# A change to a kernel

A Trainium2 kernel in Tile. Each change is traced through the code before it is run; then its result is given, and at the end why.

## The inputs

From the reference program:

~~~python
D_MODEL = 1024
BATCH = 1
SEQ = 2048
DEPTH = 1
D_MIX = 2 * D_MODEL
D_ATT = D_MIX // 2
ATT_HEAD_DIM = 64
ATT_HEADS = D_ATT // ATT_HEAD_DIM
ATT_STEPS = 128
DILATIONS = (1, 4, 16)
D_SSM = D_MIX - D_ATT
SSM_HEAD_DIM = 64
SSM_HEADS = D_SSM // SSM_HEAD_DIM
SSM_GROUPS = 2
SSM_STATE = 128
CONV_WIDTH = 4
CHUNK = 128
D_CONV = D_SSM + 2 * SSM_GROUPS * SSM_STATE
D_IN_PROJ = 4 * D_ATT + D_SSM + D_CONV + SSM_HEADS
SPLITS = (D_ATT, 2 * D_ATT, 3 * D_ATT, 4 * D_ATT, 4 * D_ATT + D_SSM, 4 * D_ATT + D_SSM + D_CONV)
NORM_EPS = 1e-5
kernel_name = 'hybrid_dilated_attn_ssd_block'
_drawn_inputs = setup_inputs
def setup_inputs(seed: int = 0) -> dict:
    key = jax.random.key(seed)
    ks = jax.random.split(key, 14)
    beta = (8.0 * DEPTH) ** -0.25
    f32 = jnp.float32
    x = jax.random.normal(ks[0], (BATCH, SEQ, D_MODEL), f32)
    col_scale = np.ones((D_IN_PROJ,), np.float32)
    col_scale[2 * D_ATT:3 * D_ATT] = beta
    col_scale[4 * D_ATT + D_SSM:4 * D_ATT + 2 * D_SSM] = beta
    w_in = jax.random.normal(ks[1], (DEPTH, D_MODEL, D_IN_PROJ), f32) * (D_MODEL ** -0.5) * jnp.asarray(col_scale)
    conv_w = jax.random.normal(ks[2], (DEPTH, CONV_WIDTH, D_CONV), f32) * (CONV_WIDTH ** -0.5)
    conv_b = 0.02 * jax.random.normal(ks[3], (DEPTH, D_CONV), f32)
    dt0 = jnp.exp(jax.random.uniform(ks[4], (DEPTH, SSM_HEADS), f32, math.log(1e-3), math.log(1e-1)))
    dt_bias = dt0 + jnp.log(-jnp.expm1(-dt0))
    a_log = jnp.log(jax.random.uniform(ks[5], (DEPTH, SSM_HEADS), f32, 1.0, 16.0))
    d_skip = 1.0 + 0.1 * jax.random.normal(ks[6], (DEPTH, SSM_HEADS), f32)
    att_norm_g = 1.0 + 0.1 * jax.random.normal(ks[7], (DEPTH, D_ATT), f32)
    ssm_norm_g = 1.0 + 0.1 * jax.random.normal(ks[8], (DEPTH, D_SSM), f32)
    w_out = jax.random.normal(ks[9], (DEPTH, D_MIX, D_MODEL), f32) * (D_MIX ** -0.5) * beta
    ln_g = 1.0 + 0.1 * jax.random.normal(ks[10], (DEPTH, D_MODEL), f32)
    ln_b = 0.02 * jax.random.normal(ks[11], (DEPTH, D_MODEL), f32)
    return {'x': x, 'w_in': w_in, 'conv_w': conv_w, 'conv_b': conv_b, 'dt_bias': dt_bias,
            'a_log': a_log, 'd_skip': d_skip, 'att_norm_g': att_norm_g, 'ssm_norm_g': ssm_norm_g,
            'w_out': w_out, 'ln_g': ln_g, 'ln_b': ln_b}
def setup_inputs(seed=0):
    import zlib
    import numpy as np
    out = dict(_drawn_inputs(seed))
    spreads = {}
    factors = {'conv_b': 3.806, 'ln_b': 2.849, 'd_skip': 2.683}
    for name, (base, spread) in spreads.items():
        noise = np.random.default_rng([zlib.crc32(name.encode()), seed]).standard_normal(out[name].shape)
        drawn = base * np.exp(spread * noise) if base else spread * noise
        out[name] = __import__('jax').numpy.asarray(drawn.astype(out[name].dtype))
    for name, factor in factors.items():
        out[name] = (out[name] * factor).astype(out[name].dtype)
    return out
~~~

## The kernel

This version passes the check below. Parts that the changes do not touch are left out, as marked.

~~~python
from contextlib import ExitStack
import numpy as np
import concourse.bass as bass
import concourse.tile as tile
from concourse import mybir
from concourse._compat import with_exitstack
F32 = mybir.dt.float32
F32R = mybir.dt.float32r
AF = mybir.ActivationFunctionType
OP = mybir.AluOpType
PSUM = bass.MemoryType.PSUM
DRAM = bass.MemoryType.DRAM
S = 2048
D = 1024
NR = 16
NJ = 128
# ... lines 17 to 22 left out
def hybrid_layer(ctx, tc, xb, xc, w52, wv, wdt, convw, convb, dtb, alog, dskp, gcol, wout,
                 lng, lnb, tabs, cst, out):
    nc = tc.nc
    def dap(t, off, ap):
        return bass.AP(tensor=t.tensor, offset=t.offset + off, ap=ap)
    ORDER = [*range(8, 16), *range(8)]
    consts = ctx.enter_context(tc.tile_pool(name="consts", bufs=1))
    dram = ctx.enter_context(tc.tile_pool(name="scr", bufs=1, space=DRAM))
    def dtile(name, shape):
        return dram.tile(shape, F32, name=name, tag=name)
# ... lines 33 to 35 left out
    d_v = [dtile(f"d_v{d}", [16, 128, D]) for d in range(2)]
# ... lines 37 to 49 left out
    ident = consts.tile([128, 128], F32, name="ident")
    one = consts.tile([128, 1], F32, name="one")
# ... lines 52 to 56 left out
    with ExitStack() as c1:
        pp = c1.enter_context(tc.tile_pool(name="pp", bufs=5, space=PSUM))
        ss = c1.enter_context(tc.tile_pool(name="ss", bufs=3, space=PSUM))
        tp = c1.enter_context(tc.tile_pool(name="tp", bufs=1, reuse_waits="tile"))
        T = {}
        def home(nm, x, dt=F32R):
            return tp.tile([128, 4, 512], dt, name=f"T{nm}{x}")
        wp = c1.enter_context(tc.tile_pool(name="wp", bufs=1, reuse_waits="tile"))
        ev = c1.enter_context(tc.tile_pool(name="ev", bufs=6, reuse_waits="tile"))
        late = c1.enter_context(tc.tile_pool(name="late", bufs=1))
# ... lines 67 to 74 left out
        class Tokens:
# ... lines 76 to 98 left out
            def at(self, nm, s):
                return self.r["X"][s.start] if nm == "X" else self.r[nm][:, s]
# ... lines 101 to 133 left out
        def column_load(q, ct0, ct1, queue, part=False):
            def load(nm, ct, h):
                q[nm] = wp.tile([128, 4, 128], F32, name="wr", bufs=7)
                queue.dma_start(q[nm], w52[ct][:, 4 * h:4 * h + 4, :])
            def first():
                if not part:
                    q["S1"] = wp.tile([128, 4, 128], F32, name="wr", bufs=7)
                load("A11", ct0, 0)
            steps = [first, lambda: load("A12", ct0, 1), lambda: load("A22", ct1, 1)]
            return steps if part else steps + [lambda: load("A21", ct1, 0)]
        def wide_load(q, s, pool):
            def load(nm, queue, ks=(0, 1, 2, 3)):
                ci, kh = int(nm[1]) - 1, int(nm[2]) - 1
                if ks[0] == 0:
                    q[nm] = pool.tile([128, 4, 256], F32, name=nm) if nm != "A12" else wp.tile([128, 4, 256], F32, name="w4")
# ... lines 149 to 186 left out
        def column_reload(W, u, q):
            def step(i):
# ... lines 189 to 191 left out
                else:
                    nm = {0: "A11", 2: "A12", 5: "A22"}[i]
# ... lines 194 to 204 left out
        def products(W, fin, to=None):
            def mm(ps, i, start=True):
                w, (th, tl) = W[i], T[LEFT[i]]
                for k in range(4):
                    nc.tensor.matmul(ps, w[:, 0, k], th[:, k], start=start and k == 0, stop=False,
                                     skip_group_check=not start)
                    nc.tensor.matmul(ps, w[:, 0, k], tl[:, k], start=False, stop=False,
                                     skip_group_check=not start)
                    nc.tensor.matmul(ps, w[:, 1, k], th[:, k], start=False, stop=(k == 3),
                                     skip_group_check=not start)
# ... lines 215 to 221 left out
            pa, pd, pc, pb = [pp.tile([128, 512], F32, name="pp") for _ in range(4)]
# ... lines 223 to 244 left out
        def wide_products(W, fin, ramp=False, more=lambda nm: None):
            def mm(ps, i, start=True):
                w, (th, tl) = W[i], T[LEFT[i]]
                order = [(r, k) for r in range(4) for k in range(4)]
                if ramp and i < 4:
                    order.sort(key=lambda x: x[1])
                for r, k in order:
                    o, t = ps[r // 2][:, 256 * (r % 2):256 * (r % 2) + 256], slice(r * NJ, r * NJ + NJ)
                    for j in range(3):
                        nc.tensor.matmul(o, (th, tl)[j == 1][:, k, t], w[:, int(j == 2), k],
                                         start=start and r % 2 == k == j == 0, stop=(k == 3 and j == 2),
                                         skip_group_check=True)
                return ps
# ... lines 258 to 263 left out
            pa, pc = t[0::2], t[1::2]
            def first():
                p5.extend(both(mm(pc, 1)))
                more("T1")
                flush()
# ... lines 269 to 299 left out
        def steps_of(p, pool, wd):
# ... lines 301 to 313 left out
            def turn():
# ... lines 315 to 319 left out
                add = lambda o, a, b: nc.vector.tensor_tensor(o, a, b, op=OP.add)
# ... lines 321 to 330 left out
        def wout_load(pool, j):
            e, hf = j // 2, j % 2
# ... lines 333 to 374 left out
        def conv_steps(U, i):
            acc, out = {}, []
            def first(c):
                acc[c] = ss.tile([128, 512], F32, name="ss")
                nc.scalar.activation(acc[c], U[:, 4 * c:4 * c + 4, :].rearrange("p s j -> p (s j)"), AF.Copy,
                                     scale=cw[:, i, 0:1])
# ... lines 381 to 407 left out
        def decays(dp):
# ... lines 409 to 448 left out
            pc = ss.tile([128, 512], F32, name="ss")
# ... lines 450 to 452 left out
            cs = late.tile([128, 16, 16], F32, name="wdr")
# ... lines 454 to 459 left out
            for i in range(2):
                nc.tensor.transpose(pt2[:, i * 128:(i + 1) * 128],
                                    cs.rearrange("p n h -> p (n h)")[:, i * 128:(i + 1) * 128], ident)
            cst2 = dp.tile([128, 2, 128], F32, name="cst2")
            nc.vector.tensor_copy(cst2, pt2[:, 0:256].rearrange("p (i l) -> p i l", l=128))
            nc.sync.dma_start(dap(d_cs, 0, [[128, 128], [128 * 128, 2], [1, 128]]), cst2)
        def copy_v(s, b):
            o = (b % 4 * 512 + b // 4 * 16) * D + 512 * s
            nc.gpsimd.dma_start(dap(d_v[1], b * 128 * D + 512 * s, [[16 * D, 8], [D, 16], [1, 512]]),
                                dap(d_v[0], o, [[64 * D, 8], [D, 16], [1, 512]]))
# ... lines 470 to 479 left out
        def ssd_decay(A):
            n, g = A["n"], A["g"]
            A["csb"] = csb = sd.tile([128, 8, 128], F32, name="csb", bufs=1)
            nc.scalar.dma_start(csb, dap(d_cs, (n * 16 + g * 8) * 128, [[0, 128], [128, 8], [1, 128]]))
        def ssd1(A):
            n, g, xs, bc, csb = [A[k] for k in ("n", "g", "xs", "bc", "csb")]
            px = ss.tile([128, 512], F32, name="ss")
            for c in range(4):
                nc.tensor.transpose(px[:, c * 128:(c + 1) * 128], xs[:, c, :], ident)
# ... lines 489 to 491 left out
            nc.tensor.transpose(pb[:, 0:128], bc[:, 0, :], ident)
            nc.tensor.matmul(pb[:, 128:256], bc[:, 0, :], bc[:, 1, :], start=True, stop=True)
            if n < 15:
                A["bs"] = bs = [sd.tile([128, 128], F32R, name=f"bs{p}", bufs=b) for p, b in (("h", 2), ("l", 1))]
                nc.scalar.copy(bs[0], pb[:, 0:128])
# ... lines 497 to 499 left out
            for h in range(8):
                nc.scalar.activation(mt[:, h, :], csb[:, h, :], AF.Relu, scale=-1.0,
                                     bias=cs[:, n, 8 * g + h:8 * g + h + 1])
        def ssd2(A):
# ... lines 504 to 509 left out
            if n < 15:
                A["xds"] = xds = [sd.tile([128, 512], F32R, name=f"xde{p}") for p in "hl"]
                nc.scalar.copy(xds[0], A["xde"])
# ... lines 513 to 544 left out
        def ssd5(A):
            n, g, xd, zt = [A[k] for k in ("n", "g", "xd", "zt")]
            if n < 15:
                bs, xds = A["bs"], A["xds"]
                pst = ss.tile([128, 512], F32, name="ss")
                for i, (a, b) in enumerate(((0, 0), (0, 1), (1, 0))):
# ... lines 551 to 572 left out
        def ssd_plan():
            nonlocal sd, H
            cps.close()
            sd = c1.enter_context(tc.tile_pool(name="sd", bufs=1, side="right", reuse_waits="tile"))
# ... lines 577 to 579 left out
            for i, at in enumerate(spots):
                n0 = at - count[0]
# ... lines 582 to 592 left out
        def ask(m, n, queue):
# ... lines 594 to 596 left out
            if kind == "v":
                if n == 1 and ph == 1 and i == 1:
                    f = wide_load(Q.setdefault(m + 1, {}), i, vr)
                    for t, nm in ((0, "A11"), (0, "A21"), (1, "A22"), (1, "A12")):
                        after(t, lambda nm=nm: f(nm, queue))
# ... lines 602 to 606 left out
            for t, f in zip(times, column_load(Q.setdefault(m + n, {}), ct, ct + 1, queue, ph == 2)):
# ... lines 608 to 631 left out
        with tc.manual_schedule(engines={E.PE, E.DVE, E.Activation, E.Pool}):
# ... lines 633 to 658 left out
            nc.scalar.copy(wdr[:, :, 0:16], wdraw)
# ... lines 660 to 662 left out
            nc.sync.dma_start(ident, cst[:, 0:128])
# ... lines 664 to 674 left out
            cs = None
            een = late.tile([128, 15, 16], F32, name="een")
            dec = late.tile([128, 15, 16], F32, name="dec")
            first = [("S1", "A21", "A22", OP.add), ("T1r", (0, 1)), (1, "S1"), ("T1r", (2, 3)), ("T1",),
                     ("S1", "S1", "A11"), ("T2r", (0, 1)), (3, "S1"), ("T2r", (2, 3))]
            for t, fs in enumerate((first, [("T2",)], [("B22",), ("A12", "A12", "S1"), ("T3r",), (4, "A12")],
# ... lines 681 to 689 left out
            for m, (ph, (kind, i)) in enumerate(jobs):
                p = ph % 2
                if m + 1 < len(jobs):
                    prepare(m)
                    if jobs[m + 1][0] != ph:
                        tok = Tokens(jobs[m + 1][0] % 2)
                        for t, nm in ((0, "R12"), (1, "R11"), (3, "R22"), (5, "R21")):
                            after(t, lambda nm=nm, k=tok: k.load(nm, nc.gpsimd))
# ... lines 698 to 702 left out
                if kind == "v":
# ... lines 704 to 711 left out
                    more = lambda nm, m=m, dt=dt: [dt[0](n) for n in MORE.get(m, {}).get(nm, ())]
# ... lines 713 to 749 left out
    with ExitStack() as c2:
        qk = [c2.enter_context(tc.tile_pool(name=f"qk{i}", bufs=1, side="right", reuse_waits="tile")) for i in range(2)]
        stp = c2.enter_context(tc.tile_pool(name="stp", bufs=2, side="right", reuse_waits="tile"))
        cm_ = c2.enter_context(tc.tile_pool(name="cm", bufs=1, side="right", reuse_waits="tile"))
        psN = c2.enter_context(tc.tile_pool(name="psN", bufs=1, space=PSUM, reuse_waits="tile"))
        io = c2.enter_context(tc.tile_pool(name="io", bufs=1, reuse_waits="tile"))
        psS = c2.enter_context(tc.tile_pool(name="psS", bufs=4, space=PSUM, reuse_waits="tile"))
        psT = c2.enter_context(tc.tile_pool(name="psT", bufs=2, space=PSUM, reuse_waits="tile"))
# ... lines 758 to 764 stand in the diff
            t = qk[A["pr"] % 2].tile([128, NR, NJ], F32, name=x)
            nc.gpsimd.dma_start(f2(t), (d_q if x == "q" else d_k)[A["pr"]])
            A[x] = {0: t} if x == "q" else t
        def load_tab(A, d, queue=nc.sync):
            pr = A["pr"]
# ... lines 770 to 784 stand in the diff
                c = kh * 16 + blk
            elif d == 1:
                c = 64 + blk // 4 * 16 + kh * 4 + blk % 4
            else:
                c = 128 + kh * 16 + blk
            return A["st"][:, c:c + 1]
        def first(d, qd, b):
            return d == 0 or qd == 0 and (d == 1 or b == 0)
        def permute(A, d):
            src, t = A["q"][0], io.tile([128, 16, 128], F32, name="ex", bufs=3)
            A["q"][d] = t
            for i in range(4):
                if d == 1:
                    for a in range(2):
                        nc.gpsimd.tensor_copy(
                            t.rearrange("p (n b) (a s j) -> p b a n s j", b=4, a=2, s=4)[:, i, a],
                            src.rearrange("p (b s) (n a j) -> p b a n s j", b=4, n=4, a=2)[:, i, a])
                else:
                    nc.gpsimd.tensor_copy(
# ... lines 804 to 833 stand in the diff
                    t = tab[:, h, 0:128] if cs.stop - cs.start == 128 else tab[:, h, 128:320]
                    nc.vector.tensor_tensor_reduce(P[:, h, cs], sp[h][:, cs], t, -0.125, 3.0e38, OP.add, OP.min,
                                                   accum_out=stat(A, 0, d, h, blk))
            return P
        def exponentials(A, d, qd, half, P, h):
            for i in range(2):
                blk, cs = 4 * qd + 2 * i + half, cols(d, qd, half, i)
                p = P[:, h, cs]
                nc.scalar.activation(p, p, AF.Exp, bias=stat(A, 0, d, h, blk), scale=-1.0,
                                     accum_out=stat(A, 1, d, h, blk))
        def warm(A):
            ps = psT.tile([128, 512], F32, name="T")
            x = A["k"]
            for n in range(2):
                nc.tensor.matmul(ps, x[:, 0, :], x[:, 4:8, :].rearrange("p r j -> p (r j)"), start=True, stop=True)
        def transposes(d, qd, half, P):
# ... lines 850 to 867 stand in the diff
            if half == 0:
# ... lines 869 to 875 stand in the diff
                nc.tensor.matmul(o, l, r, start=start, stop=True, skip_group_check=True)
            for i in range(2):
                m = at(2 * i + half)
                if first(d, qd, 2 * i + half):
                    for h in range(2):
                        mm(out(i, h, 0, 128), v[:, m, 64 * h:64 * h + 64], pt[:, h, i], half == 0)
# ... lines 882 to 898 stand in the diff
                    if d == 0:
                        copy = nc.vector.tensor_copy if i else nc.scalar.copy
                        copy(f2(num[:, 4 * qd + 2 * i:4 * qd + 2 * i + 2, :]), nm)
                    elif d == 1:
                        o = num.rearrange("p (b s) (n a j) -> p n b a s j", b=4, a=2, j=16)[:, qd, 2 * i:2 * i + 2]
                        nc.scalar.copy(o, nm.rearrange("p (b a s j) -> p b a s j", b=2, a=2, s=4))
                    else:
                        j = 8 * (4 * qd + 2 * i)
                        nc.scalar.copy(num[:, :, j:j + 16].rearrange("p r (n j) -> p n r j", j=4),
                                       nm.rearrange("p (n r j) -> p n r j", r=16, j=4))
        def statistics(A, part):
            pr, st, dst = A["pr"], A["st"], d_st[A["pr"]]
            w = (128, 64)[part]
            ps = psT.tile([128, 512], F32, name="T")
            nc.tensor.transpose(ps[0:w, 0:128], st[:, 128 * part:128 * part + w], ident)
            t = cm_.tile([128, 128], F32, name="sT", bufs=1)
            rows, j = ((slice(64, 128), 16), (slice(0, 64), 4))[part]
            if part == 0:
                nc.scalar.copy(t[0:64], ps[0:64, 0:128])
            nc.scalar.copy(t[rows].rearrange("p (r a j) -> p a r j", a=2, j=j),
                           ps[rows, 0:128].rearrange("p (a r j) -> p a r j", a=2, j=j))
            if part == 0:
                nc.sync.dma_start(dap(dst, 0, [[128, 64], [1, 128]]), t[0:64])
                for n in range(4):
                    nc.sync.dma_start(dap(dst, 4 * S + 32 * n, [[512, 16], [128, 4], [1, 32]]),
                                      t[64 + 16 * n:80 + 16 * n].rearrange("b (s j) -> b s j", j=32))
            else:
                for kh in range(4):
                    nc.sync.dma_start(dap(dst, (8 + kh) * S, [[8, 16], [128, 16], [1, 8]]),
                                      t[16 * kh:16 * kh + 16].rearrange("b (r j) -> b r j", j=8))
        def gather(A):
            cm = A["cm"] = cm_.tile([128, 3, 2, 32], F32, name="cm")
            (nc.gpsimd if A["pr"] == 7 else nc.sync).dma_start(cm, dap(d_st[A["pr"]], 0, [[32, 128], [2 * S, 6], [1, 32]]))
        def weights(A, part):
            m_, s_ = A["cm"][:, :, 0], A["cm"][:, :, 1]
            eng = nc.vector if A["pr"] == 7 else nc.gpsimd
            if part == 0:
                mm = A["mm"] = cm_.tile([128, 32], F32, name="mm")
                nc.vector.tensor_tensor(mm, m_[:, 0], m_[:, 1], op=OP.min)
                nc.vector.tensor_tensor(mm, mm, m_[:, 2], op=OP.min)
                eng.tensor_tensor(m_, mm[:, None, :].to_broadcast([128, 3, 32]), m_, op=OP.subtract)
            mm = A["mm"]
            if part == 1:
                nc.scalar.activation(m_, m_, AF.Exp)
                eng.tensor_tensor(s_, s_, m_, op=OP.mult)
                eng.tensor_tensor(mm, s_[:, 0], s_[:, 1], op=OP.add)
                eng.tensor_tensor(mm, mm, s_[:, 2], op=OP.add)
            if part == 2:
                nc.vector.reciprocal(mm, mm)
                eng.tensor_tensor(m_, m_, mm[:, None, :].to_broadcast([128, 3, 32]), op=OP.mult)
                nc.sync.dma_start(dap(d_wd[A["pr"]], 0, [[32, 128], [2 * S, 3], [1, 32]]), m_)
        def broadcast(A, d):
            wb = A["w", d] = cm_.tile([128, NR, NJ], F32, name="wb", bufs=3)
            if d and A["pr"] < 7:
                nc.vector.memset(wb[:, 0, 0:1], 0.0)
            for h in range(2):
                nc.sync.dma_start(f2(wb[64 * h:64 * h + 64]), dap(d_wd[A["pr"]], (d * 2 + h) * S, [[0, 64], [1, S]]))
        def load_z(A):
            A["zt"] = cm_.tile([128, NR, NJ], F32, name="wb", bufs=3)
            nc.sync.dma_start(f2(A["zt"]), d_za[A["pr"]])
        def keep_u(A, queue):
            queue.dma_start(dap(d_ua, A["pr"] * 128, [[7 * 128, 128], [128 * 7 * 128, 16], [1, 128]]),
                            A["u"].rearrange("p (n t) -> p n t", t=128))
        def combine(A, k):
# ... lines 963 to 967 left out
            if k in (0, 1, 3):
# ... lines 969 to 971 left out
                wb = A["wb"] = A.pop(("w", d))
                eng.tensor_tensor(wb, A["num"][d], wb, op=OP.mult)
                if k == 0:
                    A["acc"] = wb
            elif k < 5:
                eng.tensor_tensor(A["wb"], A["wb"], A["acc"], op=OP.add)
                A["acc"] = A["wb"]
            elif last:
                for i in range(4):
                    u7.append(io.tile([128, 2, 2, 128], F32, name="PT", bufs=4).rearrange("p a b t -> p (a b) t"))
                    eng.tensor_tensor(u7[i].rearrange("p n (r j) -> p r n j", j=8), pv(A["acc"])[:, :, 4 * i:4 * i + 4],
                                      pv(zt7)[:, :, 4 * i:4 * i + 4], op=OP.mult)
            else:
                zt = A["zt"]
                u = f2(cm_.tile([128, NR, NJ], F32, name="wb", bufs=3))
                eng.tensor_tensor(pu(u), pv(A["acc"]), pv(zt), op=OP.mult)
                A["u"] = u
        ring = {"ex": (io, 3), "v": (io, 3), "vs": (io, 3), "num": (cm_, 6), "wb": (cm_, 3)}
# ... lines 990 to 994 left out
        def load_w(e, hf, name=None, queue=nc.gpsimd):
            if name:
                W[e] = big(name).rearrange("p (a c) -> p a c", a=2)
            s = slice(0, D) if hf is None else slice(hf * 512, hf * 512 + 512)
            queue.dma_start(W[e][:, :, s], d_wo[e][:, :, s])
        def row():
            return f2(io.tile([128, 2, 512], F32, name="P", bufs=3))
        def part(t, a):
            return t[:, a * D:a * D + D].rearrange("p (c t) -> p c t", t=128)
        def fetch_raw(n, br, u=None):
            u = raw[n, br] = (row() if u is None else u).rearrange("p (c t) -> p c t", t=128)
            queue = nc.gpsimd if (n, br) in ((0, 0), (1, 0)) else nc.sync
            if br:
                for g in range(2):
                    queue.dma_start(u[:, 4 * g:4 * g + 4], d_us[g][n])
            else:
                queue.dma_start(u[:, 0:7], d_ua[n])
        def split(n, br, cs=slice(0, 8), parts=(0, 1)):
# ... lines 1013 to 1015 left out
            if not br and cs.stop == 8:
                nc.vector.tensor_copy(u[:, 7, :], u7[n // 4][:, n % 4])
            if 0 in parts:
                nc.scalar.copy(part(t, 0)[:, cs], u[:, cs])
            if 1 in parts:
                (nc.gpsimd if (n, br) == (0, 1) else nc.vector).tensor_tensor(
                    part(t, 1)[:, cs], u[:, cs], part(t, 0)[:, cs].bitcast(F32), op=OP.subtract)
        def squares(n, br):
# ... lines 1024 to 1026 left out
            sr[n, br] = f2(io.tile([128, 2, 128], F32, name=tbs[0], bufs=1))[:, 0:128]
            nc.vector.tensor_reduce(sr[n, br], u.rearrange("p c t -> p t c"), axis=mybir.AxisListType.X, op=OP.add)
        def residual(n):
            o = O[n] = os_[n // 2][:, n % 2 * D:n % 2 * D + D] if n < 4 else O.pop(n - 4)
# ... lines 1031 to 1034 left out
        banks = [("S", psS), ("S", psS), ("S", psS), ("S", psS), ("T", psT), ("T", psT)]
        pns = ["N0", "N1"]
        def product(n, br, hf):
            t = SP[n, br]
            uh, ul = part(t, 0), part(t, 1)
            s = slice(hf * 512, hf * 512 + 512)
# ... lines 1041 to 1048 left out
            if hf:
# ... lines 1050 to 1055 left out
            nc.scalar.activation(r, pn[:, 0:1], AF.Sqrt, bias=epst, scale=1.0 / D)
            nc.vector.reciprocal(r, r)
            return ps
        def add(n, br, hf, ps):
            r, o = small[:, 8 * n + br:8 * n + br + 1], O[n][:, hf * 512:hf * 512 + 512]
            nc.vector.scalar_tensor_tensor(o, ps, r, o, op0=OP.mult, op1=OP.add)
        def norm(n):
            o = O[n]
            stt = small[:, 128 + 12 * (n % 2):140 + 12 * (n % 2)].rearrange("p (h c) -> p h c", h=2)
            for hf in range(2):
                nc.vector.bn_stats(stt[:, hf], o[:, hf * 512:hf * 512 + 512])
# ... lines 1067 to 1071 left out
            rows = out[n * 128:(n + 1) * 128]
            if n == 15:
                for s in (slice(0, 512), slice(512, D)):
# ... lines 1075 to 1077 left out
                    nc.sync.dma_start(rows[:, s], o[:, s])
                return
            nc.vector.tensor_scalar(o, o, mv[:, 0:1], sd_, op0=OP.subtract, op1=OP.mult)
            nc.gpsimd.tensor_tensor(o, o, lg, op=OP.mult)
            nc.gpsimd.tensor_tensor(o, o, lb, op=OP.add)
            nc.sync.dma_start(rows, o)
        O = {}
# ... lines 1085 to 1094 stand in the diff
        E = mybir.EngineType
        with tc.manual_schedule(engines={E.PE, E.DVE, E.Activation, E.Pool, E.SP}):
            for i in range(len(todo) + TA + 1):
                if i < len(todo):
                    pr, d, qd, half = todo[i]
                    if i == 0:
                        pairs[0] = load_pair(0)
                        load_tab(pairs[0], 0, nc.gpsimd)
                        load_x(pairs[0], "q")
                        load_x(pairs[0], "k")
# ... lines 1105 to 1113 stand in the diff
                    P = pts[i] = scores(pairs[pr], d, qd, half)
                    unit = lambda h, A=pairs[pr], u=(d, qd, half), P=P: exponentials(A, *u, P, h)
                    unit(0)
                    split_ = i > TA and todo[i - TA - 1][1] == 0 and todo[i - TA - 1][3] == 1
                    if not split_:
                        unit(1)
                    if i < 4:
                        warm(pairs[0])
                if 0 <= i - TA < len(todo):
                    pr, d, qd, half = todo[i - TA]
                    pts[i - TA] = transposes(d, qd, half, pts[i - TA])
                if i > TA:
                    pr, d, qd, half = todo[i - TA - 1]
                    values(pairs[pr], d, qd, half, pts.pop(i - TA - 1))
                    if i < len(todo) and split_:
                        unit(1)
                    if (d, qd, half) == (1, 3, 1):
                        statistics(pairs[pr], 0)
                    if (d, qd, half) == (2, 3, 1):
                        if pr < 7:
                            load_tab(pairs[pr + 1], 1)
# ... lines 1135 to 1151 stand in the diff
                    if pr and at in ((0, 3, 0), (1, 0, 1), (1, 2, 0)):
                        broadcast(pairs[pr - 1], d + (at == (1, 2, 0)))
                    if pr < 7 and at == (1, 1, 1):
                        load_tab(pairs[pr + 1], 0)
                    if pr and at == (2, 0, 0):
                        load_z(pairs[pr - 1])
                    if pr == 7 and at in ((2, 0, 1), (2, 1, 0)):
                        split(0, 1, slice(4 * qd, 4 * qd + 4), (0,))
                    if pr == 7 and at == (2, 1, 0):
                        split(0, 1, parts=(1,))
                    if at in STEPS:
                        k, x, nx, *dd = STEPS[at]
                        if pr and k is not None:
# ... lines 1165 to 1179 stand in the diff
                    if at == (1, 2, 0):
                        X = big("ex", F32)
                        for j in range(2):
                            fetch_raw(j, 1, X[:, j * D:j * D + D])
        with tc.manual_schedule(engines={E.PE, E.DVE, E.Activation, E.Pool}):
            A = pairs[7]
            small = stp.tile([128, 192], F32, name="st")
            os_.append(X)
            free.append(big("ex"))
# ... lines 1189 to 1194 left out
            items = [(4 * j + k, hf) for j in range(2) for k, hf in
                     ((0, 0), (1, 0), (2, 0), (0, 1), (1, 1), (2, 1), (3, 0), (3, 1))]
            items += [(k, hf) for k in range(8, 32) for hf in range(2)]
# ... lines 1198 to 1200 left out
            for i, (k, hf) in enumerate(items):
                n, br = ops[k]
                ps = product(n, br, hf)
                adds.append((n, br, hf, ps))
                if i == 2:
# ... lines 1206 to 1211 left out
                    load_w(0, 0, "num")
# ... lines 1213 to 1218 left out
                if br == 0 and hf:
                    norm(n)
                if i in splits:
# ... lines 1222 to 1230 left out
                    if i == 0:
                        keep_u(pairs[6], nc.scalar)
# ... lines 1233 to 1238 left out
                if i == 3:
                    fetch_raw(0, 0)
                    for j in range(2, 4):
                        scaled(j)
                    for j in range(3, 6):
                        combine(A, j)
# ... lines 1245 to 1252 stand in the diff
                        load_w(e, 1)
                    lgb = big("wb", F32)
                    lg, lb = lgb[:, 0:D], lgb[:, D:2 * D]
                    nc.sync.dma_start(lg, dap(lng, 0, [[0, 128], [1, D]]))
                    nc.sync.dma_start(lb, dap(lnb, 0, [[0, 128], [1, D]]))
                    split(0, 0)
# ... lines 1259 to 1262 left out
def _tables():
# ... lines 1264 to 1266 left out
    def fill(lo, qpos, kpos, dil):
        steps = qpos - kpos
        ok = (steps >= 0) & (steps <= 128)
        for h in range(16):
            t[h, :, lo:lo + steps.shape[1]] = np.where(ok, np.float32(-8.0) * slopes[h] * (steps * dil).astype(np.float32),
                                                       np.float32(-8.0 * BIG))
    fill(0, p[:, None], p[None, :], 16)
    c = np.arange(192)
    for lo, dil, within, kw in ((128, 4, 4 * (p % 16) + p % 64 // 16, 16 * (p % 64 // 16) + 4 * (p % 4) + p % 16 // 4),
                                (448, 1, 16 * (p % 4) + np.array(RR)[p % 64 // 4],
# ... lines 1277 to 1283 stand in the diff
    c = np.zeros((128, 256), np.float32)
    p = np.arange(128)
    tl = 16 * (p % 8) + np.array(RR)[p // 8]
    c[:, 0:128] = np.eye(128)
    c[:, 128:256] = tl[:, None] <= tl[None, :]
    return c
def _arrays(x, w_in, conv_w, conv_b, dt_bias, a_log, d_skip, att_norm_g, ssm_norm_g, w_out, ln_g, ln_b):
    A = {}
# ... lines 1292 to 1300 left out
    A["convb"] = conv_b[0].reshape(12, 128).T
    A["dtb"] = np.broadcast_to(dt_bias[0], (128, 16))
    A["alog"] = np.broadcast_to(a_log[0], (128, 16))
    A["dskp"] = np.repeat(d_skip[0].reshape(8, 2).T, 64, axis=0)
    A["gcol"] = np.concatenate([att_norm_g[0], ssm_norm_g[0]]).reshape(16, 128).T
# ... lines 1306 to 1311 left out
def kernel(**inputs):
# ... lines 1313 to 1316 left out
    args = [nc.dram_tensor(n, a.shape, mybir.dt.from_np(a.dtype), kind="ExternalInput").ap()
            for n, a in arrays.items()]
    args.append(nc.dram_tensor("out_0_dram", (S, D), F32, kind="ExternalOutput").ap())
# ... lines 1320 to 1324 left out
~~~

## The check

Each version is built for the chip and then run in the instruction-level simulator with its race detector on. The run must end, and the outputs must be finite and agree with the reference within bounds. A version can fail by a data race, a semaphore race, a deadlock, NaN or inf, wrong values, a read of memory that it has not written, or a refusal by the build. The simulator fills memory that was never written with NaN and refuses most reads of bytes that still belong to an earlier tile. Tile gives a tile its slot at its first write; tiles of one tag take their slots in the order in which the code first writes them, while other ready work may be reordered; a deadlock over slots is found when the kernel is built.

## Change 1, to the kernel above

~~~diff
--- before.py
+++ after.py
@@ -758,7 +758,7 @@
         f2 = lambda a: a.rearrange("p r j -> p (r j)")
         f4 = lambda a: a.rearrange("p a b j -> p (a b j)")
         def load_pair(pr):
-            A = {"pr": pr, "num": [], "tab": {}, "v": {}, "vs": {}}
+            A = {"pr": pr, "num": [], "tab": {}, "v": {}}
             A["st"] = stp.tile([128, 192], F32, name="st")
             return A
         def load_x(A, x):
@@ -770,15 +770,14 @@
             tb = A["tab"][d] = io.tile([128, 2, (128, 320, 320)[d]], F32, name=f"tb{d}", bufs=1)
             c0 = (0, 128, 448)[d]
             queue.dma_start(tb, tabs[2 * pr:2 * pr + 2, :, c0:c0 + tb.shape[2]].rearrange("h p c -> p h c"))
-        def load_v(A, x, d, queue=nc.gpsimd):
-            o, t, c0 = int(x == "vs"), io.tile([128, 16, 128], F32, name=x, bufs=3), A["pr"] * 128
-            A[x][d] = t
+        def load_v(A, d, queue=nc.gpsimd):
+            t, c0 = io.tile([128, 16, 128], F32, name="v", bufs=3), A["pr"] * 128
+            A["v"][d] = t
             if d == 0:
                 for j in range(4):
-                    nc.gpsimd.dma_start(t[j:128:4], dap(d_v[0], j * D + c0, [[64 * D, 32], [4 * D, 16], [1, 128]]))
+                    queue.dma_start(t[j:128:4], dap(d_v[0], j * D + c0, [[64 * D, 32], [4 * D, 16], [1, 128]]))
             else:
-                queue.dma_start(t[:, 0:16 - o], dap(d_v[d % 2], 64 * o * D + c0,
-                                                        [[D, 128], [128 * D, 16 - o], [1, 128]]))
+                queue.dma_start(t, dap(d_v[d % 2], c0, [[D, 128], [128 * D, 16], [1, 128]]))
         def stat(A, k, d, h, blk):
             kh = 2 * k + h
             if d == 0:
@@ -804,30 +803,31 @@
                         t.rearrange("p n (a r j) -> p n a r j", a=2, j=4)[:, 4 * i:4 * i + 4],
                         src.rearrange("p r (n a j) -> p n a r j", a=2, j=4)[:, 4 * i:4 * i + 4])
         def cols(d, qd, half, i):
-            w = 128 if first(d, qd, 2 * i + half) else 192
-            return slice(384 - w, 384) if i else slice(0, w)
+            return slice(192 * i, 192 * i + (128 if first(d, qd, 2 * i + half) else 192))
         def keys(A, d, qd, bq, h, a):
             k, f = A["k"][64 * h:64 * h + 64], first(d, qd, bq)
             if d == 0:
-                return k[:, 4 * qd + bq, :]
+                return [(0, 128, k[:, 4 * qd + bq, :])]
             w = 16 if d == 1 else 4
             j = 2 * w * (qd if d == 1 else 4 * qd + bq)
-            lo, hi = (j, j + 2 * w) if f else (j + w * (a - 2), j + w * (a + 1))
-            k = k[:, 4 * bq:4 * bq + 4, lo:hi] if d == 1 else k[:, :, lo:hi]
-            return k.rearrange("p r (c j) -> p c r j", j=4)
+            parts = [(0, j, j + 2 * w)] if f else [(0, j, j + 2 * w), (128, j - w, j)] if a else [(0, j - 2 * w, j + w)]
+            at = lambda lo, hi: k[:, 4 * bq:4 * bq + 4, lo:hi] if d == 1 else k[:, :, lo:hi]
+            return [(c, c + 64 * (hi - lo) // w, at(lo, hi).rearrange("p r (c j) -> p c r j", j=4)) for c, lo, hi in parts]
         def scores(A, d, qd, half):
             P = io.tile([128, 2, 512], F32, name="P", bufs=3)
             tab = A["tab"][d]
             sp = [psS.tile([128, 512], F32, name="S") for h in range(2)]
             for i in range(2):
-                blk, cs = 4 * qd + 2 * i + half, cols(d, qd, half, i)
-                for h in range(2):
-                    for a in range(2):
-                        o, kv = sp[h][64 * a:64 * a + 64, cs], keys(A, d, qd, 2 * i + half, h, a)
-                        if d:
-                            o = o.rearrange("p (c r j) -> p c r j", r=kv.shape[2], j=4)
-                        nc.tensor.matmul(o, A["q"][d][64 * h:64 * h + 64, blk, 64 * a:64 * a + 64], kv,
-                                         start=True, stop=True)
+                blk = 4 * qd + 2 * i + half
+                for n in range(2):
+                    for h in range(2):
+                        for a in range(2):
+                            for c0, c1, kv in keys(A, d, qd, 2 * i + half, h, a)[n:n + 1]:
+                                o = sp[h][64 * a:64 * a + 64, 192 * i + c0:192 * i + c1]
+                                if d:
+                                    o = o.rearrange("p (c r j) -> p c r j", r=kv.shape[2], j=4)
+                                nc.tensor.matmul(o, A["q"][d][64 * h:64 * h + 64, blk, 64 * a:64 * a + 64], kv,
+                                                 start=True, stop=True)
             for h in range(2):
                 for i in range(2):
                     blk, cs = 4 * qd + 2 * i + half, cols(d, qd, half, i)
@@ -850,18 +850,21 @@
             tp = psT.tile([128, 2, 2, 128], F32, name="T")
             for h in range(2):
                 for i in range(2):
-                    nc.tensor.transpose(tp[:, h, i], P[:, h, 256 * i:256 * i + 128], ident)
+                    nc.tensor.transpose(tp[:, h, i], P[:, h, 192 * i:192 * i + 128], ident)
             pt = io.tile([128, 2, 2, 128], F32, name="PT", bufs=4)
             nc.vector.tensor_copy(pt, tp)
-            new = [i for i in range(2) if not first(d, qd, 2 * i + half)]
-            if not new:
+            new = slice(int(first(d, qd, half)), 2 - int(first(d, qd, 2 + half)))
+            if new.start >= new.stop:
                 return pt, None
-            tc_ = psT.tile([128, 2, 2, 128], F32, name="T")
+            tc_ = psT.tile([128, 2, 2, 64], F32, name="T")
             for h in range(2):
-                nc.tensor.transpose(tc_[:, 0, h], P[:, h, 128:256], ident)
-            pc = io.tile([128, 2, 128], F32, name="PC", bufs=2)
-            rows = slice(64 * new[0], 128)
-            nc.vector.tensor_copy(pc[rows], tc_[rows, 0])
+                for i in range(new.start, new.stop):
+                    for a in range(2):
+                        r = slice(64 * a, 64 * a + 64)
+                        nc.tensor.matmul(tc_[r, h, i], P[r, h, 192 * i + 128:192 * i + 192], ident[r, r],
+                                         start=True, stop=True)
+            pc = io.tile([128, 2, 2, 64], F32, name="PC", bufs=2)
+            nc.vector.tensor_copy(pc[:, :, new], tc_[:, :, new])
             return pt, pc
         def values(A, d, qd, half, pts):
             pt, pc = pts
@@ -869,7 +872,7 @@
                 if qd == 0:
                     A["num"].append(cm_.tile([128, NR, NJ], F32, name="num", bufs=6))
                 A["N"] = [psN.tile([128, 512], F32, name=f"N{i}") for i in range(2)]
-            num, v, vs = A["num"][d], A["v"][d], A["vs"].get(d)
+            num, v = A["num"][d], A["v"][d]
             at = lambda bq: 4 * bq + qd if d == 1 else 4 * qd + bq
             out = lambda i, h, lo, hi: A["N"][i][64 * h:64 * h + 64, 128 * half + lo:128 * half + hi]
             def mm(o, l, r, start):
@@ -882,17 +885,16 @@
                     continue
                 for a in range(2):
                     for h in range(2):
-                        w = (v, vs)[a != i][:, m - (a == i == 0 or a != i), 64 * h:64 * h + 64]
-                        mm(out(i, h, 64 * a, 64 * a + 64), w, pt[:, h, i, 64 * a:64 * a + 64], half == 0 and a == 0)
-            for a in range(2):
-                for i in range(2):
-                    m, rows = at(2 * i + half), slice(64 * i, 64 * i + 64)
+                        mm(out(i, h, 64 * a, 64 * a + 64), v[:, m - 1 + a, 64 * h:64 * h + 64],
+                           pt[:, h, i, 64 * a:64 * a + 64], half == 0 and a == 0)
+            for b in range(2):
+                for a in range(2):
+                    i, rows = a ^ b, slice(64 * a, 64 * a + 64)
                     if first(d, qd, 2 * i + half):
                         continue
                     for h in range(2):
-                        w = v[rows, m - i] if a == i else vs[rows, m - 2 * i]
-                        mm(out(i, h, 64 * a, 64 * a + 64), w[:, 64 * h:64 * h + 64],
-                           pc[rows, h, 64 * a:64 * a + 64], False)
+                        mm(out(i, h, 64 * a, 64 * a + 64), v[rows, at(2 * i + half) - a, 64 * h:64 * h + 64],
+                           pc[rows, h, i], False)
             if half == 1:
                 for i in range(2):
                     nm = A["N"][i][:, 0:256]
@@ -1085,10 +1087,10 @@
         pairs = {}
         STEPS = {(1, 0, 0): (0, "q", 1),
                  (1, 1, 0): (1, "k", 1), (1, 2, 0): (2, "v", 1, 0), (1, 3, 0): (3, None, 0), (2, 0, 0): (None, "v", 1, 1),
-                 (2, 1, 0): (4, "vs", 1, 1), (2, 2, 0): (5, None, 0)}
-        LOADS = {(1, 0, 0): ((8, None, "k_0"),), (1, 1, 0): ((9, None, "q_0"),), (1, 2, 0): ((11, None, "vs"),),
-                 (1, 3, 0): ((12, 0, "q_1"), (13, 0, "v")), (2, 1, 0): ((10, None, "ex"),),
-                 (2, 2, 0): ((14, 0, "v"), (15, 0, "vs"))}
+                 (2, 1, 0): (4, None, 0), (2, 2, 0): (5, None, 0)}
+        LOADS = {(5, 2, 1, 0): ((8, None, "vs"),), (6, 0, 1, 0): ((9, None, "vs"),), (6, 2, 1, 0): ((10, None, "vs"),),
+                 (7, 1, 0, 0): ((11, None, "k_0"),), (7, 1, 1, 0): ((12, None, "q_0"),), (7, 1, 3, 0): ((13, None, "q_1"),),
+                 (7, 2, 0, 0): ((14, 0, "v"),), (7, 2, 1, 0): ((15, 0, "v"),), (7, 2, 2, 0): ((2, 0, "ex"),)}
         todo = [(pr, d, qd, half) for pr in range(8) for d in range(3) for qd in range(4) for half in range(2)]
         pts = {}
         TA = 2
@@ -1105,9 +1107,7 @@
                         for k in range(3):
                             if k:
                                 load_tab(pairs[0], k, nc.gpsimd)
-                            load_v(pairs[0], "v", k)
-                            if k:
-                                load_v(pairs[0], "vs", k)
+                            load_v(pairs[0], k)
                         permute(pairs[0], 1)
                     if (d, qd, half) == (0, 0, 0):
                         permute(pairs[pr], 2)
@@ -1135,17 +1135,16 @@
                         statistics(pairs[pr], 1)
                         gather(pairs[pr])
                         if pr == 7:
-                            for e in range(12, 16):
+                            for e in (14, 15):
                                 load_w(e, 1)
                     at = d, qd, half
                     if at == (0, 0, 0) and pr < 7:
                         pairs[pr + 1] = load_pair(pr + 1)
                     if at == (0, 0, 0) and pr:
-                        load_v(pairs[pr], "v", 2, nc.sync)
-                        load_v(pairs[pr], "vs", 2, nc.sync)
+                        load_v(pairs[pr], 2, nc.sync)
                     if pr and at == (0, 2, 0):
                         load_tab(pairs[pr], 2)
-                    if pr > 1 and at == (1, 0, 0):
+                    if pr > 1 and at == (0, 0, 1):
                         keep_u(pairs[pr - 2], nc.sync)
                     if pr and at in ((0, 2, 0), (0, 2, 1), (0, 3, 0)):
                         weights(pairs[pr - 1], 2 * qd + half - 4)
@@ -1165,15 +1164,16 @@
                             combine(pairs[pr - 1], k)
                         if x and pr + nx < 8 and (pr or nx):
                             if dd:
-                                load_v(pairs[pr + nx], x, dd[0])
+                                load_v(pairs[pr + nx], dd[0])
                             else:
                                 load_x(pairs[pr + nx], x)
                     if at == (2, 2, 0) and pr < 7:
                         permute(pairs[pr + 1], 1)
+                    if not half:
+                        for e, hf, name in LOADS.get((pr, d, qd, 0), ()):
+                            load_w(e, hf, name)
                     if pr < 7:
                         continue
-                    for e, hf, name in LOADS.get(at, ()):
-                        load_w(e, hf, name)
                     if at == (2, 0, 0):
                         zt7 = cm_.tile([128, NR, NJ], F32, name="num", bufs=6)
                         free += [big("num"), big("num")]
@@ -1245,8 +1245,9 @@
                         if j < 5:
                             add(*adds.pop(0))
                 if i == 4:
-                    for e, name in enumerate(("num", "vs", "v", "wb", "num", "wb", "num")):
-                        load_w(1 + e, 0, name)
+                    for e, name in enumerate(("num", None, "v", "wb", "num", "wb", "num")):
+                        if name:
+                            load_w(1 + e, 0, name)
                         if e == 2:
                             fetch_raw(1, 0)
                     for e in range(8):
@@ -1277,7 +1278,7 @@
                                  16 * (p % 4) + np.array(RR)[p % 64 // 4])):
         q = 64 * (p // 64) + within
         fill(lo, q[:, None], 64 * (p // 64)[None, :] + kw[None, :], dil)
-        k = 64 * (p[:, None] // 64 + c[None, :] // 64 - 2) + kw[c % 64][None, :]
+        k = 64 * (p[:, None] // 64 + (c[None, :] // 64 + p[:, None] // 64) % 3 - 2) + kw[c % 64][None, :]
         fill(lo + 128, q[:, None], k, dil)
     return t
 def _consts():
~~~

### Trace

1. Hunks in order.
- `load_pair`, `load_v`: the shifted `vs` copy is dropped; `v` loads all 16 blocks.
- `cols`, `keys`, `scores`: block i sits at `192*i`; the `a=1` keys are split into own (columns 0:128) and previous (128:192); psS "S".
- `transposes`: `P` offsets `192*i`; the tail chunk is transposed by 64×64 matmuls into `tc_` (psT "T", [128,2,2,64]); `pc` has a new shape.
- `values`: new `v` indices, loop `i = a ^ b`; psN N0, N1.
- `STEPS`, `LOADS`: weights move to tags vs, k_0, q_0, q_1, v, ex, keyed by pair.
- Prologue and the loads at (0,0,0): no `vs`. Second halves only for e = 14, 15. `keep_u` moves earlier.
- Tail: `W[2]` half 0 is no longer loaded at `i == 4`.
- `_tables`: key chunks rotate for rows 64 to 127.

2. Does the table match `keys`? Chunks are 64 keys, counted from the block's first chunk as 0. For `a=0`, `(0, j-2w, j+w)` gives chunks -2, -1, 0; the table gives `0 + (cc+0)%3 - 2` = -2, -1, 0. For `a=1`, `(0, j, j+2w)` gives 0, 1 and `(128, j-w, j)` gives -1; the table gives `1 + (cc+1)%3 - 2` = 0, 1, -1. Widths `64*(hi-lo)//w` are 192, 128, 64. They agree, and all 192 columns are written on both row halves before `tensor_tensor_reduce` reads `cs`.

3. Does the second `start=True` in `scores` spoil the first part? The Trainium skill ("PSUM — Partial Sum Buffer") states that a first matmul clears the written-bits of its bank and quadrants, not the data. Each matmul here is a group of one, so nothing accumulates afterwards. The trip `n=1` runs only `a=1` of non-first blocks (`[n:n + 1]` is empty otherwise). `sp[h]` gives each row tile `64*h` its own bank, which the `n` loop does not alter.

4. `values`, first pass. `pt[:, h, i]` has keys in columns 0:128 on its partitions. For `a=0` these are chunks -2, -1, which is block `m-1`; for `a=1` chunks 0, 1, which is block `m`. `v[:, m - 1 + a]` matches both. For d=2, qd=0, bq=1: m=1, blocks 0 and 1. For d=1, qd=1, bq=0: m=1, block 0. Last, m=15: blocks 14 and 15. All are within the 16 loaded blocks.

5. `values`, second pass. `pc[rows, h, i]` for `a=0` holds chunk 0, which is rows 0:64 of block m; `v[rows, m - 0]` matches. For `a=1` it holds chunk -1, rows 64:128 of block m-1; `v[rows, m - 1]` matches. Both operands start at partition `64*a`. The order is b=0: (a0,i0), (a1,i1); b=1: (a0,i1), (a1,i0). Adjacent different row tiles inside one b go to N0 and N1. Across b, N1 receives rows 64 (b=0) directly followed by rows 0 (b=1). The old loop ran (a0,i0), (a0,i1), (a1,i0), (a1,i1) with `rows` tied to i, so every bank saw a single row tile in this pass.

6. Following that access. Take d=2, qd=1, half=0, where neither block is first. The four middle matmuls are:
- b0,a1,i1,h0: row tile 64, N1[0:64, 64:128]
- b0,a1,i1,h1: row tile 64, N1[64:128, 64:128]
- b1,a0,i1,h0: row tile 0, N1[0:64, 0:64]
- b1,a0,i1,h1: row tile 0, N1[64:128, 0:64]

So row tiles 64 and 0 both write bank N1, partitions 0:64, two instructions apart. The same holds on partitions 64:128. The PSUM page states that different row tiles cannot access one bank at the same time, that software must synchronise them, and that two such writes into one bank and quadrant raise the collision error. The columns are disjoint, but the page counts by bank and quadrant, not by address. All four read the same `pc` and `v`, produced before the first, so no data wait falls between them. No line of the diff adds a dependency. The tiles (64,0), (64,64), (0,0), (0,64) are four distinct array quadrants, and the Trainium skill ("TensorE: Matmul & The Clock Gate") states that matmuls in distinct row groups run concurrently. Start and end in program order do not exclude overlap. This is a bank conflict that nothing printed orders.

7. The new matmuls in `transposes`. `tc_[r, h, i]` is one tile in one bank, 256 fp32 columns. With `a=0` the row tile is 0 and the output is partitions 0:64; with `a=1` the row tile is 64 and the output is partitions 64:128. Two row tiles share a bank back to back, but in disjoint quadrants 0-1 and 2-3. The measured collision is per bank and quadrant, so this is the milder case; the vendor sentence on row tiles is worded per bank, so it stays a secondary risk. Numerically `P[r].T @ ident[r, r]` is the 64×64 transpose, with keys landing on partitions `r`.

8. Does the copy read unwritten PSUM? For d=2, qd=0, half=0, `first` is true for b=0 and false for b=2, so `new` = 1:2; only i=1 is written and copied, and `values` skips i=0. For d=1, qd=0 and for d=0, `new` = 1:1 and `pc` is None. Otherwise `new` = 0:2. Both `r` halves are written for each i in `new`, which closes the read.

9. Weight coverage. e = 8 to 13 load whole (`hf` None). e = 14, 15 load half 0 in `LOADS` and half 1 in `for e in (14, 15)`. e = 2 loads half 0 at (7,2,2,0), and half 1 in `for e in range(8)`. `enumerate` keeps `e == 2` for `fetch_raw(1, 0)`. The `if not half` guard fires each key once.

10. Slots.
- vs: 3 slots, three weights 8, 9, 10, no other user.
- v: pair 7's v0, v1, v2, then W14 at (2,0,0) and W15 at (2,1,0) on the finished v0 and v1; the tail's "v" takes v2's slot after the last `values`.
- ex: q1, q2 of pair 7; `X` at (1,2,0) takes the slot of pair 6's q2; W2 at (2,2,0) takes q1's slot, finished; the tail's `big("ex")` takes q2's.
- k_0, q_0 belong to pair 6, which is finished. q_1 was last read by d=0 scores and `permute`.
The body of `big` is left out. No cycle appears in the printed lines.

11. `keep_u(pairs[pr - 2])` at (0,0,1). `u` is set by `combine(.., 5)` at (2,2,0) of the previous pair, which is earlier. The store precedes the `broadcast` calls that reuse the wb slots, so the earlier position only frees the slot sooner.

12. Weighing. Layouts, table, indices and weight loads agree, so wrong values and unwritten reads are not expected. The fault that stands is step 6: two row tiles write the same bank and quadrants of N1 with only queue order between them. It is first met in pair 0 at d=1, qd=1. Step 7's shared bank comes slightly earlier in the same unit and would be the same class. The forecast is a PSUM bank conflict reported as a data race.

Verdict before the run: it fails with a data race (chance of passing: 42 in 100).

### Result

The version failed with a data race.

~~~text
PsumBankConflict: PSUM bank conflict (core 0): PE WRITE(N1_11523) and the earlier PE WRITE(N1_11523) both use PSUM bank 1, partitions 0-31, and nothing orders them: the earlier instruction is PE instruction #6025 and engine PE is only synchronized with PE instructions through #5990. PSUM collision: two Tensor Engine matmuls from different row tiles (stationary operands at SBUF partitions 64 and 0, tiling mode 64x64) write the same PSUM bank quadrant (partitions 0-63 and 0-63) without ordering. The PE array runs different row tiles of one tiling mode concurrently; on trn2 this is NRT error 1004 (PSUM_COLLISION) at 4 or more fp32 columns per matmul and silently wrong sums at 1-2 columns.
Prior Instruction I-11534 :  PE Matmult out=[dt.float32@N1_11523_set+64:[[512, 64], [1, 64]]] in=[dt.float32@PC_11473_set+16448:[[256, 64], [1, 64]], dt.float32@v_11037_set+132096:[[2048, 64], [1, 64]]] start_tensor_calc=False stop_tensor_calc=True tile_size=(64, 64) tile_position=(64, 0) 
Current Instruction I-11536 :  PE Matmult out=[dt.float32@N1_11523_set:[[512, 64], [1, 64]]] in=[dt.float32@PC_11473_set+64:[[256, 64], [1, 64]], dt.float32@v_11037_set+1152:[[2048, 64], [1, 64]]] start_tensor_calc=False stop_tensor_calc=True tile_size=(64, 64) tile_position=(0, 0) 
~~~

## Trying a fix

Step 6 found it: I-11534 (tile position 64, 0) and I-11536 (0, 0) are its h0 pair for i=1 into N1, partitions 0-63, from the new `i = a ^ b`. A repair must give each bank one row tile. Banking outputs by `a` instead of `i` does so.

~~~diff
--- before.py
+++ after.py
@@ -875,17 +875,13 @@
             num, v = A["num"][d], A["v"][d]
             at = lambda bq: 4 * bq + qd if d == 1 else 4 * qd + bq
-            out = lambda i, h, lo, hi: A["N"][i][64 * h:64 * h + 64, 128 * half + lo:128 * half + hi]
+            out = lambda i, h, a: A["N"][a][64 * h:64 * h + 64, 64 * (2 * i + half):64 * (2 * i + half) + 64]
             def mm(o, l, r, start):
                 nc.tensor.matmul(o, l, r, start=start, stop=True, skip_group_check=True)
             for i in range(2):
-                m = at(2 * i + half)
-                if first(d, qd, 2 * i + half):
-                    for h in range(2):
-                        mm(out(i, h, 0, 128), v[:, m, 64 * h:64 * h + 64], pt[:, h, i], half == 0)
-                    continue
+                m, f = at(2 * i + half), first(d, qd, 2 * i + half)
                 for a in range(2):
                     for h in range(2):
-                        mm(out(i, h, 64 * a, 64 * a + 64), v[:, m - 1 + a, 64 * h:64 * h + 64],
-                           pt[:, h, i, 64 * a:64 * a + 64], half == 0 and a == 0)
+                        mm(out(i, h, a), v[:, m if f else m - 1 + a, 64 * h:64 * h + 64],
+                           pt[:, h, i, 64 * a:64 * a + 64], half == 0 and i == 0)
             for b in range(2):
                 for a in range(2):
@@ -894,5 +890,5 @@
                         continue
                     for h in range(2):
-                        mm(out(i, h, 64 * a, 64 * a + 64), v[rows, at(2 * i + half) - a, 64 * h:64 * h + 64],
+                        mm(out(i, h, a), v[rows, at(2 * i + half) - a, 64 * h:64 * h + 64],
                            pc[rows, h, i], False)
             if half == 1:
@@ -901,12 +897,11 @@
                     if d == 0:
                         copy = nc.vector.tensor_copy if i else nc.scalar.copy
-                        copy(f2(num[:, 4 * qd + 2 * i:4 * qd + 2 * i + 2, :]), nm)
+                        copy(num[:, 4 * qd:4 * qd + 4, 64 * i:64 * i + 64], nm.rearrange("p (b j) -> p b j", j=64))
                     elif d == 1:
-                        o = num.rearrange("p (b s) (n a j) -> p n b a s j", b=4, a=2, j=16)[:, qd, 2 * i:2 * i + 2]
-                        nc.scalar.copy(o, nm.rearrange("p (b a s j) -> p b a s j", b=2, a=2, s=4))
+                        o = num.rearrange("p (b s) (n a j) -> p n a b s j", b=4, a=2, j=16)[:, qd, i]
+                        nc.scalar.copy(o, nm.rearrange("p (b s j) -> p b s j", b=4, s=4))
                     else:
-                        j = 8 * (4 * qd + 2 * i)
-                        nc.scalar.copy(num[:, :, j:j + 16].rearrange("p r (n j) -> p n r j", j=4),
-                                       nm.rearrange("p (n r j) -> p n r j", r=16, j=4))
+                        o = num.rearrange("p r (n a j) -> p a n r j", a=2, j=4)[:, i, 4 * qd:4 * qd + 4]
+                        nc.scalar.copy(o, nm.rearrange("p (n r j) -> p n r j", r=16, j=4))
         def statistics(A, part):
             pr, st, dst = A["pr"], A["st"], d_st[A["pr"]]
~~~

In the second pass N0 now receives only row tile 0 and N1 only row tile 64. Each bank still holds 256 columns, four blocks of 64, and is started once per partition half, at half 0 and i = 0. The new risk is the three copies into `num`, whose patterns were recounted to 256 elements each. Step 7's bank has disjoint quadrants and ran before the reported instruction. What runs after the old stopping point remains untested. Chance of passing: 82 in 100.

The patched version passed the check.

The run confirms that banking by `a` removes the reported conflict and that the regrouped outputs and copies give right values; the patched version was not run on a chip. It cures the fault. The try's "must" is too strict: a bank may take two row tiles if a semaphore wait orders them, and the measured collision is per bank and quadrant. It gives up the single 128-column matmul of first blocks, d=0 included, where no tail needed it. The try's "its h0 pair" is step 6's pattern at d=1, not step 6's d=2 example. In `transposes`, `tc_` still takes two row tiles in one bank.

## Why change 1 failed

The rule comes from the Trainium skill ("PSUM — Partial Sum Buffer"): two matmuls from different row tiles of one tiling mode must not write one bank and quadrant without synchronisation. Before the change, `slice(64 * i, 64 * i + 64)` tied the row tile to the bank that `i` chose. A chip would be harmed: these matmuls write 64 columns, and from 4 columns on the collision raises error 1004.

The trace in hindsight. Step 6 decided it: its first and third matmuls show the pattern that was reported, and step 12's "d=1, qd=1" holds. Pair 0 is likely, being first in issue order, but the message names no pair.

Step 7's second risk, two row tiles writing `tc_` in different quadrants of one bank, was not reported, and the patched version keeps those lines. That settles the checker alone; the vendor sentence is worded per bank, so the chip case stays open. Step 10 rested on the left-out `big`, including the meaning of `k_0`, `q_0`, `q_1` and "no other user" of `vs`; the patched version passed with those loads unchanged.

To carry over. When a change reorders matmuls that use only some of the array's rows, or changes which index selects their operand partitions, list the PSUM bank, quadrant and row tile of each matmul in issue order, and check that no bank and quadrant receives two different row tiles of one tiling mode with only PE queue order between them. Disjoint columns do not separate them.
